# A change to a kernel

A Trainium2 kernel in raw Bass for eight cores. Each change is traced through the code before it is run; then its result is given, and at the end why.

## The inputs

From the reference program:

~~~python
D_MODEL = 1024
BATCH = 2
SEQ = 8192
DEPTH = 1
D_MIX = D_MODEL
CONF_WIDTH = D_MIX // 2
SCONV_WIDTH = D_MIX - CONF_WIDTH
CONF_KERNEL = 31
SCONV_KERNEL = 3
D_IN = 2 * CONF_WIDTH + 3 * SCONV_WIDTH
N_GROUPS = 4
EXPERTS_PER_GROUP = 4
N_EXPERTS = N_GROUPS * EXPERTS_PER_GROUP
TOP_K_IN_GROUP = 2
D_EXPERT = 256
D_PLE = 256
LN_EPS = 1e-5
ALPHA = (2.0 * DEPTH) ** 0.25
BETA = (8.0 * DEPTH) ** -0.25
def setup_inputs(seed: int = 0) -> dict:
    key = jax.random.key(seed)
    ks = jax.random.split(key, 32)
    f32 = jnp.float32
    nrm = lambda k, shape, s: jax.random.normal(k, shape, f32) * s
    L = DEPTH
    return {
        "x": nrm(ks[0], (BATCH, SEQ, D_MODEL), 1.0),
        "p": nrm(ks[1], (DEPTH, BATCH, SEQ, D_PLE), 1.0),
        "ln_in_g": 1.0 + nrm(ks[2], (D_MODEL,), 0.02),
        "ln_in_b": nrm(ks[3], (D_MODEL,), 0.02),
        "w_in": nrm(ks[4], (L, D_MODEL, D_IN), D_MODEL ** -0.5),
        "b_in": nrm(ks[5], (L, D_IN), 0.02),
        "conf_dw_w": nrm(ks[6], (L, CONF_KERNEL, CONF_WIDTH), CONF_KERNEL ** -0.5),
        "conf_dw_b": nrm(ks[7], (L, CONF_WIDTH), 0.02),
        "conf_ln_g": 1.0 + nrm(ks[8], (L, CONF_WIDTH), 0.02),
        "conf_ln_b": nrm(ks[9], (L, CONF_WIDTH), 0.02),
        "sc_w": nrm(ks[10], (L, SCONV_KERNEL, SCONV_WIDTH), SCONV_KERNEL ** -0.5),
        "sc_b": nrm(ks[11], (L, SCONV_WIDTH), 0.02),
        "w_out": nrm(ks[12], (L, D_MIX, D_MODEL), BETA * D_MIX ** -0.5),
        "b_out": nrm(ks[13], (L, D_MODEL), 0.02),
        "ln1_g": 1.0 + nrm(ks[14], (L, D_MODEL), 0.02),
        "ln1_b": nrm(ks[15], (L, D_MODEL), 0.02),
        "w_rg": nrm(ks[16], (L, D_MODEL, N_GROUPS), D_MODEL ** -0.5),
        "b_rg": nrm(ks[17], (L, N_GROUPS), 0.01),
        "w_re": nrm(ks[18], (L, D_MODEL, N_EXPERTS), D_MODEL ** -0.5),
        "b_re": nrm(ks[19], (L, N_EXPERTS), 0.01),
        "w_gate": nrm(ks[20], (L, N_EXPERTS, D_MODEL, D_EXPERT), D_MODEL ** -0.5),
        "w_up": nrm(ks[21], (L, N_EXPERTS, D_MODEL, D_EXPERT), D_MODEL ** -0.5),
        "w_down": nrm(ks[22], (L, N_EXPERTS, D_EXPERT, D_MODEL), BETA * D_EXPERT ** -0.5),
        "w_pg": nrm(ks[23], (L, D_MODEL, D_MODEL), D_MODEL ** -0.5),
        "b_pg": nrm(ks[24], (L, D_MODEL), 0.02),
        "w_pp": nrm(ks[25], (L, D_PLE, D_MODEL), BETA * D_PLE ** -0.5),
        "ln2_g": 1.0 + nrm(ks[26], (L, D_MODEL), 0.02),
        "ln2_b": nrm(ks[27], (L, D_MODEL), 0.02),
    }
~~~

## The kernel

This version passes the check below. Parts that the changes do not touch are left out, as marked.

~~~python
import contextlib
import numpy as np
import concourse.bass as bass
import concourse.mybir as mybir
from concourse.bass_utils import run_bass_kernel_spmd
F32 = mybir.dt.float32
I32 = mybir.dt.int32
BF16 = mybir.dt.bfloat16
AF = mybir.ActivationFunctionType
ALU = mybir.AluOpType
AX = mybir.AxisListType
NCORES = 8
SBUF0 = 16512
SBUF_SIZE = 212800
NT = 2048
HALO = 32
D = 1024
DIN = 2560
NE = 16
DE = 256
DPLE = 256
NSLOT = 128
NCLASS = 24
EPS = 1e-5
ALPHA = 2.0 ** 0.25
BIG = 1.0e30
PP_BIN = 0
PP_LNG = 20
PP_LNB = 28
PP_DWW = 36
PP_DWB = 160
PP_CLG = 164
PP_CLB = 168
PP_SCW = 172
PP_SCB = 184
PP_MASK = 188
PP_N = 189
R_LNIG, R_LNIB, R_L1G, R_L1B, R_L2G, R_L2B, R_BOUT, R_BPG, R_CDB = [i * 1024 for i in range(9)]
class SemBook:
    def __init__(self, nc, stack):
        self.nc = nc
        self.stack = stack
        self.by_name = {}
    def __call__(self, name):
        if name not in self.by_name:
            self.by_name[name] = self.nc.alloc_semaphore(name="s_" + name)
        return self.by_name[name]
class Turn:
    def __init__(self, sem):
        self.eng = None
        self.sem = sem
        self.n = 0
    def on(self, eng):
        self.eng = eng
        return self
    def step(self, ins):
        ins.then_inc(self.sem, 1)
        self.n += 1
    def sync(self):
        if self.n:
            self.eng.wait_ge(self.sem, self.n)
class Area:
    def __init__(self, nc, start, end):
        self.nc = nc
        self.at = SBUF0 + start
        self.end = SBUF0 + end
    def __call__(self, name, shape, dtype):
        size = 2 if dtype == BF16 else 4
        for n in shape[1:]:
            size *= n
        t = self.nc.alloc_sbuf_tensor_at(name, shape, dtype, offset=self.at)
        self.at += (size + 31) // 32 * 32
        assert self.at <= self.end, (name, self.at - SBUF0)
        return t
def build_nc():
    nc = bass.Bass("TRN2", target_bir_lowering=False)
    dt_in = lambda n, s: nc.dram_tensor(n, s, F32, kind="ExternalInput").ap()
# ... lines 78 to 95 left out
    out = nc.dram_tensor("out", [NT, D], F32, kind="ExternalOutput").ap()
    x1_dram = nc.dram_tensor("x1_spill", [NT, D], F32).ap()
    xh_dram = nc.dram_tensor("xh_spill", [NT + NSLOT, D], BF16).ap()
    y_dram = nc.dram_tensor("y_spill", [NT, D], F32).ap()
    g_dram = nc.dram_tensor("g_spill", [512, 4, 520], BF16).ap()
    flags_dram = nc.dram_tensor("flags_spill", [1, 16], I32).ap()
# ... lines 102 to 106 left out
    with contextlib.ExitStack() as st:
        sm = SemBook(nc, st)
        dve_in_order = Turn(sm("dve_in_order"))
        banks = [st.enter_context(nc.psum_tensor("pb%d" % i, [128, 512], F32)) for i in range(8)]
        def bkb(i):
            return banks[i][:].bitcast(BF16)
# ... lines 113 to 131 left out
        def ppc(c, n=1):
            return pps[:, c:c + n]
# ... lines 134 to 140 left out
        NRES = 5
# ... lines 142 to 156 left out
        G = one("G", [128, 16, 136], BF16)
# ... lines 158 to 198 left out
        JA = 20
# ... lines 200 to 203 left out
        hs = [slice(0, 512), slice(512, 1024)]
# ... lines 205 to 207 left out
        NSLOTS = 45
        def at_ct(p):
            return 8 * p + 8
        def at_out(g):
            return 8 * (g // 4) + 9 + g % 4
        def at_ln1(g):
            return 8 * (g // 4) + 13 + g % 4 if g < 12 else at_out(g) + 1
        def at_xt(g):
            return at_ln1(g) + 1
        def at_logit(g):
            return at_ln1(g) + 2
        def at_top(p):
            return (20, 28, 37, 40)[p]
        def tiles_at(k, slot_of, n=16):
            return [g for g in range(n) if slot_of(g) == k]
        def nproj(sl):
            return 2 if sl < 4 else 3
# ... lines 225 to 242 left out
        USE = {key: n for n, key in enumerate(use_order)}
        def bank_of(*key):
            return banks[USE[key] % 7]
        def free_sem(*key):
            return sm("bank_free%d" % (USE[key] % 7))
        def slab_cols(sl):
            return (sl * 256, 256) if sl < 4 else (1024 + (sl - 4) * 384, 384)
        def rows_of(dram, g, first=0):
            r0 = first + 512 * (g // 4)
            return dram[r0:r0 + 512, :].rearrange("(u q) d -> q u d", q=4)[g % 4]
# ... lines 253 to 256 left out
        def load_expert(eng, e_, part):
            wgu, wd = wslot[e_ % 12]
            if part == 0:
                eng.dma_start(out=wgu[:, :, 0:256], in_=w_gate[e_].rearrange("(dc p) f -> p dc f", p=128)).then_inc(
                    sm("w_exp%d" % (e_ % 12)), 16)
            elif part == 1:
                eng.dma_start(out=wgu[:, :, 256:512], in_=w_up[e_].rearrange("(dc p) f -> p dc f", p=128)).then_inc(
                    sm("w_exp%d" % (e_ % 12)), 16)
            else:
                eng.dma_start(out=wd[:], in_=w_down[e_].rearrange("(fc p) d -> p fc d", p=128)).then_inc(
                    sm("w_exp%d" % (e_ % 12)), 16)
        def mixer_sync(eng):
            def full(*key):
                eng.wait_ge(sm("bank_full"), USE[key] + 1)
# ... lines 271 to 335 left out
        def mixer_tensor(eng):
            def bank(*key):
                n = USE[key]
                if n >= 7:
                    eng.wait_ge(sm("bank_free%d" % (n % 7)), n // 7)
                return banks[n % 7]
            def transposes(tt):
                for j in range(4):
                    eng.wait_ge(sm("xcb_done"), 4 * tt + j + 1)
                for dc in range(8):
                    b = bank("x", tt, dc)[:].bitcast(BF16)
                    for j in range(4):
                        i_ = eng.transpose(b[:, j * 128:(j + 1) * 128], chunk(xcb[j], dc), idb[:])
                    i_.then_inc(sm("bank_full"), 1)
# ... lines 350 to 356 left out
            for k in range(NSLOTS):
# ... lines 358 to 388 left out
                for g in tiles_at(k, at_out):
# ... lines 390 to 399 left out
                    for h in range(2):
# ... lines 401 to 403 left out
                        for c in range(4):
                            eng.matmul(b[:, :], catA[:, c, qc], wob[:, c, hs[h]], start=False, stop=False)
                        eng.matmul(b[:, :], ones_b[0:33, :], brow_hl[:, hs[h]], start=False, stop=True).then_inc(
                            sm("bank_full"), 1)
                if tt < 4 and sl in (5, 6):
# ... lines 409 to 470 left out
        def mixer_scalar(eng):
            def full(*key):
                eng.wait_ge(sm("bank_full"), USE[key] + 1)
            def taps_of(j0, j1):
                for j in range(j0, j1):
                    i_ = eng.activation(wt_taps[:, :, j], wk[:], AF.Copy, bias=0.0, scale=mask32[:, j:j + 1])
                return i_
            def evacuate(tt):
                if tt >= 2:
                    full("pj", tt - 2, 7, 2)
                for dc in range(0, 8, 2 if tt == 0 else 1):
                    full("x", tt, dc)
                    i_ = eng.activation(xnT[tt % 2][:, dc, :], bank_of("x", tt, dc)[:].bitcast(BF16)[:, 0:512], AF.Identity,
                                        bias=ppc(PP_LNB + dc), scale=ppc(PP_LNG + dc))
                    i_.then_inc(free_sem("x", tt, dc), 1)
                    n = USE["x", tt, dc]
                    eng.wait_ge(sm("bank_free%d" % (n % 7)), n // 7 + 1)
                    eng.sem_inc(sm("xnT_done"), 1)
            eng.wait_ge(sm("xh_stats"), 1)
            eng.activation(rs_in[0:32, 16:17], mv_in[0:32, 16, 1:2], AF.Sqrt, bias=EPS, scale=1.0).then_inc(sm("xh_std"), 1)
            eng.wait_ge(sm("wk_in"), 32)
            taps_of(0, 4)
            eng.wait_ge(sm("x_stats"), 4)
            eng.activation(rs_in[:, 0:4], mv_in[:, 0:4, 1], AF.Sqrt, bias=EPS, scale=1.0).then_inc(sm("x_std"), 1)
            eng.wait_ge(sm("pps_in"), 16)
            full("xh")
# ... lines 497 to 503 left out
            for k in range(NSLOTS):
# ... lines 505 to 509 left out
                if tt < 4:
# ... lines 511 to 515 left out
                    if sl < 4:
                        eng.activation(sv[n % 3][:], bank_of("pj", tt, sl, 1)[:], AF.Sigmoid, bias=ppc(PP_BIN + 2 * i + 1),
                                       scale=1.0).then_inc(free_sem("pj", tt, sl, 1), 1)
                    else:
                        eng.activation(sv[n % 3][:], bank_of("pj", tt, sl, 1)[:], AF.Identity,
                                       bias=ppc(PP_BIN + 8 + 3 * i + 1), scale=1.0).then_inc(free_sem("pj", tt, sl, 1), 1)
                if tt == 0:
                    full("halo", sl)
                    if sl < 4:
                        if i >= 1:
                            eng.wait_ge(sm("glu_h1"), i)
                        eng.activation(htmp[0][:], bank_of("halo", sl)[:, 32:64], AF.Sigmoid, bias=ppc(PP_BIN + 2 * i + 1),
                                       scale=1.0).then_inc(sm("halo_sig"), 1)
                    else:
                        if i >= 1:
                            eng.wait_ge(sm("cv_h1"), i)
                        eng.activation(htmp[2][:], bank_of("halo", sl)[:, 32:64], AF.Identity, bias=ppc(PP_BIN + 8 + 3 * i + 1),
                                       scale=1.0).then_inc(sm("halo_v"), 1)
                for p in tiles_at(k, at_ct, 4):
                    if p >= 1:
                        full("o", 4 * p - 1, 1)
                    for i in range(4):
                        full("ct", p, i)
                        eng.activation(catA[:, i, :], bank_of("ct", p, i)[:], AF.Silu, bias=ppc(PP_CLB + i),
                                       scale=ppc(PP_CLG + i)).then_inc(free_sem("ct", p, i), 1)
                for p in tiles_at(k, at_top, 4):
                    eng.wait_ge(sm("dg_done"), p + 1)
                    eng.activation(exg[:], dg[:], AF.Exp, bias=0.0, scale=1.0).then_inc(sm("exg_done"), 1)
                    eng.wait_ge(sm("e21_in"), p + 1)
                    eng.activation(e21[:], e21[:], AF.Exp, bias=0.0, scale=1.0).then_inc(sm("e21_done"), 1)
                if sl == 5 and 1 <= tt <= 3:
                    g0 = 4 * (tt - 1)
                    eng.wait_ge(sm("mv1_done"), g0 + 4)
                    eng.activation(rs1[:, g0:g0 + 4], mv1[:, g0:g0 + 4, 1], AF.Sqrt, bias=EPS, scale=1.0).then_inc(sm("std1_done"), 4)
                for g in tiles_at(k, at_out):
                    if g >= 12:
                        eng.wait_ge(sm("mv1_done"), g + 1)
                        eng.activation(rs1[:, g:g + 1], mv1[:, g, 1:2], AF.Sqrt, bias=EPS, scale=1.0).then_inc(sm("std1_done"), 1)
                if sl == 5 and tt < 3:
                    g0 = 4 * (tt + 1)
                    eng.wait_ge(sm("x_stats"), g0 + 4)
                    eng.activation(rs_in[:, g0:g0 + 4], mv_in[:, g0:g0 + 4, 1], AF.Sqrt, bias=EPS, scale=1.0).then_inc(sm("x_std"), 1)
                if sl == 7 and tt < 4:
                    eng.wait_ge(sm("c_mv"), 4 * (tt + 1))
                    if tt >= 1:
                        eng.wait_ge(sm("c_norm"), 4 * tt)
                    eng.activation(crs[:], cmv[:, :, 1], AF.Sqrt, bias=EPS, scale=1.0).then_inc(sm("c_std"), 1)
                if sl == 7 and tt < 3:
                    evacuate(tt + 1)
# ... lines 565 to 575 left out
        def mixer_vector(eng):
            own = dve_in_order.on(eng)
            def seq(ins):
                own.step(ins)
                own.sync()
            def full(*key):
                eng.wait_ge(sm("bank_full"), USE[key] + 1)
            def freed(*key):
                n = USE[key]
                eng.wait_ge(sm("bank_free%d" % (n % 7)), n // 7 + 1)
            def x_stats(tt, j):
                g = tt * 4 + j
                eng.wait_ge(sm("rows_in%d" % j), 16 * (tt + 1))
                eng.bn_stats(sth[:, j, 0, :], xt4[:, j, 0:512])
                seq(eng.bn_stats(sth[:, j, 1, :], xt4[:, j, 512:1024]))
                eng.bn_aggr(mv_in[:, g, :], sth[:, j, :, :]).then_inc(sm("x_stats"), 1)
            def x_norm(tt):
                g0 = tt * 4
                eng.wait_ge(sm("x_std"), tt + 1)
                seq(eng.reciprocal(rs_in[:, g0:g0 + 4], rs_in[:, g0:g0 + 4]))
                for j in range(4):
                    g = g0 + j
                    eng.tensor_scalar(xcb[j], two(xt4[:, j, :]), mv_in[:, g, 0:1], rs_in[:, g:g + 1],
                                      ALU.subtract, ALU.mult).then_inc(sm("xcb_done"), 1)
            def taps(o, cv_, w, t_):
                return eng.scalar_tensor_tensor(o, cv_, ppc(w), t_, ALU.mult, ALU.add)
# ... lines 602 to 604 left out
            seq(eng.bn_stats(sth[0:32, 4, 1, :], xth[:, 512:1024]))
            eng.bn_aggr(mv_in[0:32, 16, :], sth[0:32, 4, :, :]).then_inc(sm("xh_stats"), 1)
            for j in range(4):
                x_stats(0, j)
# ... lines 609 to 615 left out
            for dc in range(1, 8, 2):
# ... lines 617 to 619 left out
                eng.tensor_scalar(xnT[0][:, dc, :], bank_of("x", 0, dc)[:].bitcast(BF16)[:, 0:512], ppc(PP_LNG + dc),
                                  ppc(PP_LNB + dc), ALU.mult, ALU.add).then_inc(free_sem("x", 0, dc), 1)
                freed("x", 0, dc)
                eng.sem_inc(sm("xnT_odd"), 1)
# ... lines 624 to 628 left out
            for k in range(NSLOTS):
# ... lines 630 to 641 left out
                if tt < 4 and sl < 4:
# ... lines 643 to 648 left out
                    eng.scalar_tensor_tensor(gl[n % 2][:, :, 8:136], quad(bank_of("pj", tt, sl, 0)[:]), ppc(PP_BIN + 2 * i),
                                             quad(sv[k % 3][:]), ALU.add, ALU.mult).then_inc(free_sem("pj", tt, sl, 0), 1)
                    freed("pj", tt, sl, 0)
                    eng.sem_inc(sm("sv_done"), 1)
                    if tt > 0:
                        eng.sem_inc(sm("glu_done"), 1)
                    else:
                        eng.wait_ge(sm("halo_sig"), i + 1)
                        eng.scalar_tensor_tensor(htmp[1][:], bank_of("halo", sl)[:, 0:32], ppc(PP_BIN + 2 * i), htmp[0][:],
                                                 ALU.add, ALU.mult).then_inc(free_sem("halo", sl), 1)
                        freed("halo", sl)
                        eng.sem_inc(sm("glu_h1"), 1)
# ... lines 661 to 663 left out
                if tt < 4 and sl >= 4:
# ... lines 665 to 670 left out
                    eng.scalar_tensor_tensor(cv[:, i % 2, :, 1:129], quad(bank_of("pj", tt, sl, 0)[:]), ppc(cb_),
                                             quad(sv[k % 3][:]), ALU.add, ALU.mult).then_inc(free_sem("pj", tt, sl, 0), 1)
                    freed("pj", tt, sl, 0)
                    eng.sem_inc(sm("sv_done"), 1)
# ... lines 675 to 698 left out
                if tt < 4 and sl in (5, 6):
                    for i in (2 * (sl - 5), 2 * (sl - 5) + 1):
# ... lines 701 to 705 left out
                        eng.tensor_tensor(cvo[:, :, 128 * i:128 * i + 128].rearrange("p s (r j) -> p r s j", r=4),
                                          bank_of("cv", tt, i)[:].rearrange("p (r s j) -> p r s j", r=4, s=4),
                                          bc_cb[:, 128 * i:128 * i + 128].rearrange("p (r j) -> p r j", r=4).unsqueeze(2).to_broadcast(
                                              [128, 4, 4, 32]), ALU.add).then_inc(free_sem("cv", tt, i), 1)
                    if sl == 6:
                        for i in range(4):
# ... lines 712 to 720 left out
                if k == 7:
                    eng.wait_ge(sm("b_const_in"), 176)
                    for part in (0, 32):
                        seq(eng.scalar_tensor_tensor(brow_f[part:part + 1, :], brow_f2[part:part + 1, :], ALPHA,
                                                     brow_f[part:part + 1, :], ALU.mult, ALU.add))
                        seq(eng.tensor_copy(brow_hl[part:part + 1, :], brow_f[part:part + 1, :]))
                    eng.tensor_tensor(brow_hl[32:33, :], brow_f[32:33, :], brow_hl[32:33, :], ALU.subtract).then_inc(
                        sm("brow_done"), 1)
                    eng.tensor_copy(tri_b[:], tri_f[:]).then_inc(sm("tri_done"), 1)
# ... lines 730 to 734 left out
                for g in tiles_at(k, at_out):
                    own.sync()
                    for h in range(2):
                        full("o", g, h)
                        eng.scalar_tensor_tensor(res[g % NRES][:, hs[h]], res[g % NRES][:, hs[h]], rs_in[:, g:g + 1],
                                                 bank_of("o", g, h)[:], ALU.mult, ALU.add).then_inc(free_sem("o", g, h), 1)
                    freed("o", g, 0)
                    eng.bn_stats(st1[:, g % 4, 0, :], res[g % NRES][:, 0:512])
                    freed("o", g, 1)
                    seq(eng.bn_stats(st1[:, g % 4, 1, :], res[g % NRES][:, 512:1024]))
                    eng.bn_aggr(mv1[:, g, :], st1[:, g % 4, :, :]).then_inc(sm("mv1_done"), 1)
                for g in tiles_at(k, at_ln1):
                    r_ = res[g % NRES]
# ... lines 748 to 754 left out
                    seq(eng.scalar_tensor_tensor(r_[:], r_[:], mv1[:, g, 0:1], bc_g1[:], ALU.subtract, ALU.mult))
                    eng.scalar_tensor_tensor(r_[:], r_[:], rs1[:, g:g + 1], bc_b1[:], ALU.mult, ALU.add).then_inc(
                        sm("x1_done"), 1)
                if tt < 3 and sl < 4:
# ... lines 759 to 761 left out
                for p in tiles_at(k, at_top, 4):
                    lgG = lg[p % 2][:, :, 0:4]
                    lgE4 = lg[p % 2][:, :, 4:20].rearrange("p a (g e) -> p a g e", g=4)
                    seq(eng.tensor_reduce(gmax[:], lgG, AX.X, ALU.max))
                    eng.tensor_tensor(dg[:], lgG, bc4(gmax), ALU.subtract).then_inc(sm("dg_done"), 1)
                    seq(eng.tensor_tensor(eq[:], lgG, bc4(gmax), ALU.is_equal))
                    seq(eng.tensor_tensor(eq[:], eq[:], prio, ALU.mult))
# ... lines 769 to 778 left out
                    seq(eng.tensor_reduce(m2_[:], le[:], AX.X, ALU.max))
                    eng.tensor_tensor(e21[:], m2_[:], m1[:], ALU.subtract).then_inc(sm("e21_in"), 1)
                    seq(eng.tensor_tensor(eq[:], le[:], bc4(m2_), ALU.is_equal))
                    seq(eng.tensor_tensor(eq[:], eq[:], prio, ALU.mult))
# ... lines 783 to 860 left out
            def full(*key):
                eng.wait_ge(sm("bank_full"), USE[key] + 1)
            def load_slab(s):
                c0, ncol = slab_cols(s % 8)
                if s >= 3:
                    b_ = s - 3
                    full("pj", b_ // 8, b_ % 8, nproj(b_ % 8) - 1)
                    if b_ < 8:
                        full("halo", b_)
                eng.dma_start(out=wslab[s % 3][:, :, 0:ncol], in_=w_in_v[:, :, c0:c0 + ncol]).then_inc(
                    sm("w_in%d" % (s % 3)), 16)
# ... lines 872 to 908 left out
        NYB = 3
# ... lines 910 to 912 left out
        PAIRS = [(a, b) for a in range(4) for b in range(a + 1, 4)]
        def expert_of(u):
            return 4 * (u // 12) + PAIRS[(u // 2) % 6][u % 2]
        def y_banks(i):
            return banks[4 + 2 * (i % 2)], banks[5 + 2 * (i % 2)]
        OV_PE, OV_ACT, OV_DVE = 13, 6, 9
        FB_PE, FB_ACT, FB_DVE = 49, 18, 33
        def load_flags(eng, name):
            eng.wait_ge(sm("flags_out"), 16)
            r = eng.alloc_register("fl_" + name)
            eng.reg_load(r, flags_dram[0:1, 0:1])
            return eng.snap(r)
        def experts_tensor(eng):
            def x_tr(i):
                eng.wait_ge(sm("xg_in%d" % (i % 4)), 16 * (i // 4 + 1))
                if i >= 1:
                    eng.wait_ge(sm("xT_done"), i)
                for dc in range(8):
                    i_ = eng.transpose(bkb(0)[:, dc * 128:(dc + 1) * 128], xg[i % 4][:, dc * 128:(dc + 1) * 128], idb[:])
                i_.then_inc(sm("xg_tr"), 1)
            def gate_up(u):
                e_ = expert_of(u)
                eng.wait_ge(sm("w_exp%d" % (e_ % 12)), 48 * (e_ // 12 + 1))
                eng.wait_ge(sm("xT_done"), u // 2 + 1)
                if u >= 2:
                    eng.wait_ge(sm("hid_done"), u - 1)
                if u >= 12 and u % 12 < 2:
                    eng.wait_ge(sm("ov_dve"), OV_DVE * (u // 12))
                for dc in range(8):
                    i_ = eng.matmul(banks[1 + u % 2][:, :], xT[(u // 2) % 2][:, dc, :], wslot[e_ % 12][0][:, dc, :],
                                    start=dc == 0, stop=dc == 7)
                i_.then_inc(sm("gu_done"), 1)
            def h_tr(u):
                eng.wait_ge(sm("hid_done"), u + 1)
                if u >= 1:
                    eng.wait_ge(sm("hT_done"), u)
                for fc in range(2):
                    i_ = eng.transpose(bkb(3)[:, fc * 128:(fc + 1) * 128], hid[u % 2][:, fc * 128:(fc + 1) * 128], idb[:])
                i_.then_inc(sm("h_tr"), 1)
# ... lines 952 to 968 left out
                def ov_gate_up(k):
                    e_ = 4 * g + k
                    if k >= 2:
                        eng.wait_ge(sm("ov_dve"), OV_DVE * g + 2 * (k - 2) + 1)
                    for dc in range(8):
                        i_ = eng.matmul(banks[1 + k % 2][:, :], xTo[:, dc, :], wslot[e_ % 12][0][:, dc, :], start=dc == 0, stop=dc == 7)
                    i_.then_inc(sm("ov_pe"), 1)
# ... lines 976 to 1063 left out
        def experts_scalar(eng):
            def x_copy(i):
                eng.wait_ge(sm("xg_tr"), i + 1)
                if i >= 2:
                    eng.wait_ge(sm("gu_done"), 2 * i - 2)
                eng.copy(xT[i % 2][:], bkb(0).rearrange("p (c t) -> p c t", c=8)).then_inc(sm("xT_done"), 1)
            def y_copy(i):
                eng.wait_ge(sm("down_done"), 2 * i + 2)
                if i >= NYB:
                    eng.wait_ge(sm("y_out%d" % (i % NYB)), 16 * (i // NYB))
                eng.copy(yb[i % NYB][:, 0:512], y_banks(i)[0][:]).then_inc(sm("y0_done"), 1)
# ... lines 1075 to 1077 left out
            for g in range(4):
                for i in range(6 * g, 6 * g + 6):
                    for u in (2 * i, 2 * i + 1):
                        eng.wait_ge(sm("gu_done"), u + 1)
                        if u >= 2:
                            eng.wait_ge(sm("hid_done"), u - 1)
                        eng.activation(sg[u % 2][:], banks[1 + u % 2][:, 0:256], AF.Silu, bias=0.0, scale=1.0).then_inc(
                            sm("silu_done"), 1)
                        if u % 2 == 0 and i + 1 < 6 * g + 6:
# ... lines 1087 to 1094 left out
                with eng.If(((flags >> g) & 1) != 0):
# ... lines 1096 to 1098 left out
                    for k in range(4):
# ... lines 1100 to 1102 left out
                        else:
                            eng.wait_ge(sm("ov_dve"), OV_DVE * g + 2 * (k - 2) + 1)
                        eng.activation(sg[k % 2][:], banks[1 + k % 2][:, 0:256], AF.Silu, bias=0.0, scale=1.0).then_inc(sm("ov_act"), 1)
                    eng.wait_ge(sm("ov_pe"), n + 13)
                    if g >= 1:
# ... lines 1108 to 1112 left out
            with eng.If(((flags >> 4) & 1) != 0):
                eng.wait_ge(sm("yo_out"), 64)
                for s in range(16):
# ... lines 1116 to 1118 left out
                    for e_ in range(NE):
                        eng.wait_ge(sm("fb_pe"), n + 3 * e_ + 2)
                        if e_ >= 1 or s >= 1:
                            eng.wait_ge(sm("fb_dve"), FB_DVE * s + 2 * e_ - 1)
                        eng.activation(sg[0][:], banks[1][:, 0:256], AF.Silu, bias=0.0, scale=1.0).then_inc(sm("fb_act"), 1)
                    eng.wait_ge(sm("fb_pe"), n + FB_PE)
                    eng.wait_ge(sm("fb_dve"), FB_DVE * (s + 1))
# ... lines 1126 to 1129 left out
            def h_copy(u):
                eng.wait_ge(sm("h_tr"), u + 1)
                if u >= 2:
                    eng.wait_ge(sm("down_done"), u - 1)
                eng.tensor_copy(hT[u % 2][:], bkb(3)[:, 0:256].rearrange("p (c t) -> p c t", c=2)).then_inc(sm("hT_done"), 1)
            def y_copy(i):
                eng.wait_ge(sm("down_done"), 2 * i + 2)
                if i >= NYB:
                    eng.wait_ge(sm("y_out%d" % (i % NYB)), 16 * (i // NYB))
                eng.tensor_copy(yb[i % NYB][:, 512:1024], y_banks(i)[1][:]).then_inc(sm("y1_done"), 1)
# ... lines 1140 to 1196 left out
        def experts_gpsimd(eng):
            def gather(i):
                if i >= 4:
                    eng.wait_ge(sm("xg_tr"), i - 3)
                eng.indirect_dma_start(out=xg[i % 4][:, :], out_offset=None, in_=xh_dram[:, :],
                                       in_offset=bass.IndirectOffsetOnAxis(ap=idx[:, i:i + 1], axis=0)).then_inc(
                                           sm("xg_in%d" % (i % 4)), 16)
            def gather_over(g):
                if g >= 1:
                    eng.wait_ge(sm("ov_pe"), OV_PE * g)
                eng.indirect_dma_start(out=xgo[:, :], out_offset=None, in_=xh_dram[:, :],
                                       in_offset=bass.IndirectOffsetOnAxis(ap=idx[:, 24 + g:25 + g], axis=0)).then_inc(
                                           sm("xgo_in"), 16)
            def scatter(i):
                eng.wait_ge(sm("y0_done"), i + 1)
                eng.wait_ge(sm("y1_done"), i + 1)
                eng.indirect_dma_start(out=y_dram[:, :], out_offset=bass.IndirectOffsetOnAxis(ap=idx[:, i:i + 1], axis=0),
                                       in_=yb[i % NYB][:, :], in_offset=None, bounds_check=NT - 1,
                                       oob_is_err=False).then_inc(sm("y_out%d" % (i % NYB)), 16)
            def scatter_over(g):
                eng.wait_ge(sm("ov_act"), OV_ACT * (g + 1))
                eng.wait_ge(sm("ov_dve"), OV_DVE * (g + 1))
                eng.indirect_dma_start(out=y_dram[:, :],
                                       out_offset=bass.IndirectOffsetOnAxis(ap=idx[:, 24 + g:25 + g], axis=0),
                                       in_=ybo[:, :], in_offset=None, bounds_check=NT - 1, oob_is_err=False).then_inc(sm("yo_out"), 16)
            eng.wait_ge(sm("zrow_out"), 16)
            for r_ in range(2):
                eng.wait_ge(sm("xh_out%d" % r_), 16 * 8)
            eng.wait_ge(sm("bank_full"), USE["counts",] + 1)
            eng.wait_ge(sm("idx_done"), 1)
# ... lines 1227 to 1230 left out
            for r_ in range(NRES):
                eng.wait_ge(sm("x1_out%d" % r_), 16 * (4 if r_ == 0 else 3))
            eng.wait_ge(sm("ybo_zero"), 1)
            for i in range(24):
# ... lines 1235 to 1259 left out
            for r_ in range(NYB):
                eng.wait_ge(sm("y_out%d" % r_), 128)
            eng.wait_ge(sm("yo_out"), 64)
            flags = load_flags(eng, "pool")
            with eng.If(((flags >> 4) & 1) != 0):
                eng.wait_ge(sm("ov_pe"), OV_PE * 4)
                def load_again(n):
                    e_ = n % 16
                    wgu, wd = wslot[n % 2]
                    if n >= 2:
                        eng.wait_ge(sm("fb_pe"), FB_PE * ((n - 2) // 16) + 3 * ((n - 2) % 16) + 4)
                    eng.dma_start(out=wgu[:, :, 0:256], in_=w_gate[e_].rearrange("(dc p) f -> p dc f", p=128)).then_inc(
                        sm("fb_w%d" % (n % 2)), 16)
                    eng.dma_start(out=wgu[:, :, 256:512], in_=w_up[e_].rearrange("(dc p) f -> p dc f", p=128)).then_inc(
                        sm("fb_w%d" % (n % 2)), 16)
                    eng.dma_start(out=wd[:], in_=w_down[e_].rearrange("(fc p) d -> p fc d", p=128)).then_inc(
                        sm("fb_w%d" % (n % 2)), 16)
                for s in range(16):
                    if s >= 1:
                        eng.wait_ge(sm("fb_pe"), FB_PE * (s - 1) + 1)
                    eng.dma_start(out=xgo[:], in_=rows_of(xh_dram, s)).then_inc(sm("fb_x"), 16)
                    for e_ in range(NE):
                        load_again(16 * s + e_)
                    eng.wait_ge(sm("fb_act"), FB_ACT * (s + 1))
                    eng.wait_ge(sm("fb_dve"), FB_DVE * (s + 1))
                    eng.dma_start(out=rows_of(y_dram, s), in_=ybo[:]).then_inc(sm("fb_out"), 16)
                eng.wait_ge(sm("fb_out"), 256)
            eng.sem_inc(sm("y_final"), 1)
        early = Area(nc, 79872, 129024)
        p16 = early("p16", [128, 16, DPLE], BF16)
        wpp = early("wpp", [128, 2, D], BF16)
        bc_g2 = early("bc_g2", [128, 1024], F32)
        bc_b2 = early("bc_b2", [128, 1024], F32)
        pT = early("pT", [128, 16, 2, 128], BF16)
        NX1 = NRES
        x1r = [early("x1r%d" % i, [128, 1024], F32) for i in range(NX1)]
        NPP = 12
        pp_ = Area(nc, 129024, 178176)
        ppv = [pp_("ppv%d" % i, [128, 1024], F32) for i in range(NPP)]
        NYR = 12
        yin = Area(nc, 12288, 61440)
        yr = [yin("yr%d" % i, [128, 1024], F32) for i in range(NYR)]
        late = Area(nc, 178176, SBUF_SIZE)
        N3 = 3
        rb = [late("rb%d" % i, [128, 1024], BF16) for i in range(N3)]
        rT = [late("rT%d" % i, [128, 8, 128], BF16) for i in range(N3)]
        gt = [late("gt%d" % i, [128, 1024], F32) for i in range(2)]
        st2 = late("st2", [128, 16, 2, 6], F32)
        mv2 = late("mv2", [128, 16, 2], F32)
        rs2 = late("rs2", [128, 16], F32)
        TURNS = 16 + 11
        def tile_of(turn, late_):
            g = turn - late_
            return g if 0 <= g < 16 else None
        R_, RB, TR, RT, MM, GP, STD2, OB = 1, 2, 3, 4, 5, 6, 6, 10
        def pp_bank(u):
            return banks[u % 6] if u < 2 * NPP else banks[4 + u % 2]
        def last_sync(eng):
            eng.wait_ge(sm("down_done"), 24)
            eng.wait_ge(sm("ov_pe"), OV_PE * 2)
            eng.dma_start(out=bc_g2[:], in_=rows[:, R_L2G:R_L2G + 1024].partition_broadcast(128)).then_inc(sm("c_const_in"), 16)
            eng.dma_start(out=bc_b2[:], in_=rows[:, R_L2B:R_L2B + 1024].partition_broadcast(128)).then_inc(sm("c_const_in"), 16)
            for r_ in range(NRES):
                eng.wait_ge(sm("x1_out%d" % r_), 16 * (4 if r_ == 0 else 3))
            for g in range(NX1):
                eng.dma_start(out=x1r[g][:, :], in_=x1_dram[g * 128:(g + 1) * 128, :]).then_inc(sm("res_in%d" % g), 16)
            eng.wait_ge(sm("y_final"), 1)
            for turn in range(TURNS):
                g = tile_of(turn, 0)
                if g is not None:
                    gr = slice(g * 128, (g + 1) * 128)
                    if g >= NYR:
                        eng.wait_ge(sm("out_done%d" % (g - NYR)), 16)
                    if g >= 4:
                        eng.wait_ge(sm("r_done"), g - 3)
                    eng.dma_start(out=yr[g % NYR][:, :], in_=y_dram[gr, :]).then_inc(sm("rows_in%d" % (g % 4)), 16)
                    if g >= NX1:
                        eng.wait_ge(sm("r_done"), g - NX1 + 1)
                        eng.dma_start(out=x1r[g % NX1][:, :], in_=x1_dram[gr, :]).then_inc(sm("res_in%d" % (g % NX1)), 16)
                g = tile_of(turn, OB)
                if g is not None:
                    eng.wait_ge(sm("ob_done"), g + 1)
                    eng.dma_start(out=out[g * 128:(g + 1) * 128, :], in_=yr[g % NYR][:, :]).then_inc(
                        sm("out_done%d" % min(g, 4)), 16)
            for k in range(5):
                eng.wait_ge(sm("out_done%d" % k), 16 if k < 4 else 192)
        def last_tensor(eng):
            def p_times(u):
                g, h = divmod(u, 2)
                if 6 <= u < 2 * NPP:
                    eng.wait_ge(sm("pp_even" if u % 2 == 0 else "pp_odd"), u // 2 - 2)
                if u == 2 * NPP:
                    eng.wait_ge(sm("pp_even"), NPP)
                    eng.wait_ge(sm("pp_odd"), NPP)
# ... lines 1354 to 1375 left out
            for turn in range(TURNS):
# ... lines 1377 to 1385 left out
                if g is not None:
# ... lines 1387 to 1390 left out
                    for h in range(2):
# ... lines 1392 to 1394 left out
                        for dc in range(8):
                            eng.matmul(b[:, :], rT[g % N3][:, dc, :], wob[:, dc, hs[h]], start=dc == 0, stop=False)
                        eng.matmul(b[:, :], ones_b[0:1, :], brow_b[0:1, hs[h]], start=False, stop=True).then_inc(
                            sm("rg_done"), 1)
                g = tile_of(turn, GP)
                if g is not None and g < 16 - NPP:
                    p_times(2 * (g + NPP))
                    p_times(2 * (g + NPP) + 1)
        def last_scalar(eng):
            for u in range(0, 2 * NPP, 2):
                eng.wait_ge(sm("pp_mm"), u + 1)
                eng.copy(ppv[u // 2][:, hs[0]], pp_bank(u)[:]).then_inc(sm("pp_even"), 1)
            for turn in range(TURNS):
                g = tile_of(turn, RB)
                if g is not None:
                    eng.wait_ge(sm("r_done"), g + 1)
                    if g >= N3:
                        eng.wait_ge(sm("r_tr"), g - N3 + 1)
                    eng.copy(rb[g % N3][:], yr[g % NYR][:]).then_inc(sm("rb_done"), 1)
                g = tile_of(turn, RT)
                if g is not None:
                    eng.wait_ge(sm("r_tr"), g + 1)
                    if g >= N3:
                        eng.wait_ge(sm("rg_done"), 2 * (g - N3) + 2)
                    eng.copy(rT[g % N3][:], bkb(6 + g % 2).rearrange("p (c t) -> p c t", c=8)).then_inc(sm("rT_done"), 1)
                g = tile_of(turn, MM)
                if g is not None:
                    for h in range(2):
                        eng.wait_ge(sm("rg_done"), 2 * g + h + 1)
                        if g >= 2:
                            eng.wait_ge(sm("gp_done"), 2 * (g - 2) + h + 1)
                            eng.wait_ge(sm("add_done"), 2 * (g - 2) + h + 1)
                        eng.activation(gt[g % 2][:, hs[h]], banks[2 * (g % 2) + h][:], AF.Sigmoid, bias=0.0, scale=1.0).then_inc(
                            sm("gate_done"), 1)
                g = tile_of(turn, GP)
                if g is not None and g < 16 - NPP:
                    for h in range(2):
                        u = 2 * (g + NPP) + h
                        eng.wait_ge(sm("pp_mm"), u + 1)
                        eng.wait_ge(sm("gp_done"), 2 * g + h + 1)
                        eng.copy(ppv[g][:, hs[h]], pp_bank(u)[:]).then_inc(sm("pp_late"), 1)
                g = tile_of(turn, STD2)
                if g is not None and g % 4 == 3:
                    eng.wait_ge(sm("mv2_done"), g + 1)
                    eng.activation(rs2[:, g - 3:g + 1], mv2[:, g - 3:g + 1, 1], AF.Sqrt, bias=EPS, scale=1.0).then_inc(sm("std2_done"), 1)
        def last_vector(eng):
            own = dve_in_order.on(eng)
            for q in range(4):
                eng.wait_ge(sm("p_tr"), q + 1)
                eng.tensor_copy(pT[:, 4 * q:4 * q + 4, :, :].rearrange("p g c t -> p (g c t)"), bkb(6 + q % 2)[:, :]).then_inc(sm("pT_done"), 1)
            for u in range(1, 2 * NPP, 2):
                eng.wait_ge(sm("pp_mm"), u + 1)
                eng.tensor_copy(ppv[u // 2][:, hs[1]], pp_bank(u)[:]).then_inc(sm("pp_odd"), 1)
            eng.wait_ge(sm("c_const_in"), 32)
            for turn in range(TURNS):
                g = tile_of(turn, R_)
                if g is not None:
                    r_ = yr[g % NYR]
                    eng.wait_ge(sm("res_in%d" % (g % NX1)), 16 * (g // NX1 + (5 if g % NX1 == 0 else 4)))
                    eng.wait_ge(sm("rows_in%d" % (g % 4)), 64 + 16 * (g // 4 + 1))
                    eng.scalar_tensor_tensor(r_[:], x1r[g % NX1][:], ALPHA, r_[:], ALU.mult, ALU.add).then_inc(sm("r_done"), 1)
                g = tile_of(turn, GP)
                if g is not None:
                    r_ = yr[g % NYR]
                    for h in range(2):
                        eng.wait_ge(sm("gate_done"), 2 * g + h + 1)
                        if g < NPP:
                            eng.wait_ge(sm("pp_even" if h == 0 else "pp_odd"), g + 1)
                        else:
                            eng.wait_ge(sm("pp_late"), 2 * (g - NPP) + h + 1)
                        eng.tensor_tensor(gt[g % 2][:, hs[h]], gt[g % 2][:, hs[h]], ppv[g % NPP][:, hs[h]], ALU.mult).then_inc(
                            sm("gp_done"), 1)
                    eng.wait_ge(sm("rb_done"), g + 1)
                    for h in range(2):
                        eng.wait_ge(sm("gp_done"), 2 * g + h + 1)
                        eng.tensor_tensor(r_[:, hs[h]], r_[:, hs[h]], gt[g % 2][:, hs[h]], ALU.add).then_inc(sm("add_done"), 1)
                    for h in range(2):
                        eng.wait_ge(sm("add_done"), 2 * g + h + 1)
                        i_ = eng.bn_stats(st2[:, g, h, :], r_[:, hs[h]])
                    own.step(i_)
                    own.sync()
                    eng.bn_aggr(mv2[:, g, :], st2[:, g, :, :]).then_inc(sm("mv2_done"), 1)
                g = tile_of(turn, OB)
                if g is not None:
                    r_ = yr[g % NYR]
                    if g % 4 == 0:
                        eng.wait_ge(sm("std2_done"), g // 4 + 1)
                        own.step(eng.reciprocal(rs2[:, g:g + 4], rs2[:, g:g + 4]))
                        own.sync()
                    own.step(eng.scalar_tensor_tensor(r_[:], r_[:], mv2[:, g, 0:1], bc_g2[:], ALU.subtract, ALU.mult))
                    own.sync()
                    eng.scalar_tensor_tensor(r_[:], r_[:], rs2[:, g:g + 1], bc_b2[:], ALU.mult, ALU.add).then_inc(sm("ob_done"), 1)
        with nc.Block() as block:
            @block.sync
            def _(eng):
                mixer_sync(eng)
                last_sync(eng)
            @block.tensor
            def _(eng):
                mixer_tensor(eng)
                experts_tensor(eng)
                last_tensor(eng)
            @block.scalar
            def _(eng):
                mixer_scalar(eng)
                experts_scalar(eng)
                last_scalar(eng)
            @block.vector
            def _(eng):
                mixer_vector(eng)
                experts_vector(eng)
                last_vector(eng)
            @block.gpsimd
            def _(eng):
                mixer_gpsimd(eng)
                experts_gpsimd(eng)
    return nc
_NC_CACHE = {}
def _prep_inputs(inp):
    f = lambda a: np.ascontiguousarray(np.asarray(a, dtype=np.float32))
    x = f(inp["x"])
    p = f(inp["p"])[0]
    w_in = f(inp["w_in"])[0]
    b_in = f(inp["b_in"])[0]
    perm = []
    for i in range(4):
        perm += list(range(i * 128, (i + 1) * 128)) + list(range(512 + i * 128, 512 + (i + 1) * 128))
    for i in range(4):
        perm += list(range(1536 + i * 128, 1536 + (i + 1) * 128))
# ... lines 1524 to 1550 left out
    shared = {
# ... lines 1552 to 1556 left out
        "wrow": wrow.reshape(128, 576), "mask": np.tile(np.eye(32, dtype=np.float32), (4, 1)),
# ... lines 1558 to 1579 left out
def kernel(**inputs):
    if "nc" not in _NC_CACHE:
        _NC_CACHE["nc"] = build_nc()
    nc = _NC_CACHE["nc"]
    maps = _prep_inputs(inputs)
    res = run_bass_kernel_spmd(nc, maps, core_ids=list(range(NCORES)))
    outs = [np.asarray(r["out"], dtype=np.float32) for r in res.results]
    full = np.stack(outs, axis=0).reshape(2, 4 * NT, D)
    return full
~~~

## The check

Each version is built for the chip and then run in the instruction-level simulator with its race detector on. The run must end, and the outputs must be finite and agree with the reference within bounds. A version can fail by a data race, a semaphore race, a deadlock, NaN or inf, wrong values, a read of memory that it has not written, or a refusal by the build. The simulator fills memory that was never written with NaN and refuses most reads of bytes that still belong to an earlier tile.

## Change 1, to the kernel above

~~~diff
--- before.py
+++ after.py
@@ -1296,22 +1296,26 @@
         NPP = 12
         pp_ = Area(nc, 129024, 178176)
         ppv = [pp_("ppv%d" % i, [128, 1024], F32) for i in range(NPP)]
-        NYR = 12
+        NYR = 14
         yin = Area(nc, 12288, 61440)
-        yr = [yin("yr%d" % i, [128, 1024], F32) for i in range(NYR)]
+        yr = [yin("yr%d" % i, [128, 1024], F32) for i in range(12)]
         late = Area(nc, 178176, SBUF_SIZE)
+        yr += [late("yr%d" % i, [128, 1024], F32) for i in range(12, NYR)]
         N3 = 3
         rb = [late("rb%d" % i, [128, 1024], BF16) for i in range(N3)]
         rT = [late("rT%d" % i, [128, 8, 128], BF16) for i in range(N3)]
         gt = [late("gt%d" % i, [128, 1024], F32) for i in range(2)]
-        st2 = late("st2", [128, 16, 2, 6], F32)
-        mv2 = late("mv2", [128, 16, 2], F32)
+        sq = [late("sq%d" % i, [128, 1024], BF16) for i in range(2)]
+        sum2 = late("sum2", [128, 16], F32)
+        nm2 = late("nm2", [128, 16], F32)
+        nm32 = late("nm32", [128, 16], F32)
+        var2 = late("var2", [128, 16], F32)
         rs2 = late("rs2", [128, 16], F32)
-        TURNS = 16 + 11
+        TURNS = 16 + 13
         def tile_of(turn, late_):
             g = turn - late_
             return g if 0 <= g < 16 else None
-        R_, RB, TR, RT, MM, GP, STD2, OB = 1, 2, 3, 4, 5, 6, 6, 10
+        R_, RB, TR, RT, MM, GP, SUM, NM, SQ, OB = 1, 2, 3, 4, 5, 6, 6, 7, 8, 12
         def pp_bank(u):
             return banks[u % 6] if u < 2 * NPP else banks[4 + u % 2]
         def last_sync(eng):
@@ -1433,10 +1437,21 @@
                         eng.wait_ge(sm("pp_mm"), u + 1)
                         eng.wait_ge(sm("gp_done"), 2 * g + h + 1)
                         eng.copy(ppv[g][:, hs[h]], pp_bank(u)[:]).then_inc(sm("pp_late"), 1)
-                g = tile_of(turn, STD2)
-                if g is not None and g % 4 == 3:
-                    eng.wait_ge(sm("mv2_done"), g + 1)
-                    eng.activation(rs2[:, g - 3:g + 1], mv2[:, g - 3:g + 1, 1], AF.Sqrt, bias=EPS, scale=1.0).then_inc(sm("std2_done"), 1)
+                g = tile_of(turn, SQ)
+                if g is not None:
+                    eng.wait_ge(sm("nm_done"), g + 1)
+                    eng.activation(sq[1][:], yr[g % NYR][:], AF.Square, bias=nm32[:, g:g + 1], scale=2.0 ** -5,
+                                   accum_out=var2[:, g:g + 1]).then_inc(sm("var_done"), 1)
+                    eng.wait_ge(sm("var_done"), g + 1)
+                    if g % 4 == 3:
+                        eng.activation(rs2[:, g - 3:g + 1], var2[:, g - 3:g + 1], AF.Sqrt, bias=EPS, scale=1.0).then_inc(sm("std2_done"), 1)
+                g = tile_of(turn, SUM)
+                if g is not None:
+                    eng.wait_ge(sm("add_done"), 2 * g + 2)
+                    if g >= 1:
+                        eng.wait_ge(sm("sum_done"), g)
+                    eng.activation(sq[0][:], yr[g % NYR][:], AF.Identity, bias=0.0, scale=1.0, accum_out=sum2[:, g:g + 1]).then_inc(
+                        sm("sum_done"), 1)
         def last_vector(eng):
             own = dve_in_order.on(eng)
             for q in range(4):
@@ -1468,12 +1483,11 @@
                     for h in range(2):
                         eng.wait_ge(sm("gp_done"), 2 * g + h + 1)
                         eng.tensor_tensor(r_[:, hs[h]], r_[:, hs[h]], gt[g % 2][:, hs[h]], ALU.add).then_inc(sm("add_done"), 1)
-                    for h in range(2):
-                        eng.wait_ge(sm("add_done"), 2 * g + h + 1)
-                        i_ = eng.bn_stats(st2[:, g, h, :], r_[:, hs[h]])
-                    own.step(i_)
-                    own.sync()
-                    eng.bn_aggr(mv2[:, g, :], st2[:, g, :, :]).then_inc(sm("mv2_done"), 1)
+                g = tile_of(turn, NM)
+                if g is not None:
+                    eng.wait_ge(sm("sum_done"), g + 1)
+                    eng.tensor_scalar(nm2[:, g:g + 1], sum2[:, g:g + 1], -1.0 / 1024, None, ALU.mult)
+                    eng.tensor_scalar(nm32[:, g:g + 1], sum2[:, g:g + 1], -1.0 / 32768, None, ALU.mult).then_inc(sm("nm_done"), 1)
                 g = tile_of(turn, OB)
                 if g is not None:
                     r_ = yr[g % NYR]
@@ -1481,7 +1495,7 @@
                         eng.wait_ge(sm("std2_done"), g // 4 + 1)
                         own.step(eng.reciprocal(rs2[:, g:g + 4], rs2[:, g:g + 4]))
                         own.sync()
-                    own.step(eng.scalar_tensor_tensor(r_[:], r_[:], mv2[:, g, 0:1], bc_g2[:], ALU.subtract, ALU.mult))
+                    own.step(eng.scalar_tensor_tensor(r_[:], r_[:], nm2[:, g:g + 1], bc_g2[:], ALU.add, ALU.mult))
                     own.sync()
                     eng.scalar_tensor_tensor(r_[:], r_[:], rs2[:, g:g + 1], bc_b2[:], ALU.mult, ALU.add).then_inc(sm("ob_done"), 1)
         with nc.Block() as block:
~~~

### Trace

1. Hunks in order:
   - Allocation: NYR goes from 12 to 14, and yr12 and yr13 come first in `late`. st2 and mv2 go; sq[0..1], sum2, nm2, nm32 and var2 are added. TURNS becomes 29, OB 12, and SUM, NM, SQ are 6, 7, 8.
   - `last_scalar`: the Sqrt at STD2 is replaced by an SQ block (nm_done, var_done, std2_done) and a SUM block (add_done, sum_done).
   - `last_vector`: bn_stats and bn_aggr leave; an NM block with two `tensor_scalar` is added.
   - OB: subtract of mv2 becomes add of nm2.

2. Space. `late` spans 178176 to 212800, 34624 bytes. The sum is yr 8192, rb 6144, rT 6144, gt 8192, sq 4096 and five [128,16] F32 tiles of 64 each, 320: 33088. That leaves 1536 bytes, so the assert holds. yr0..yr11 fill 12288 to 61440 exactly (49152 bytes).

3. Do the shifted buffers collide with earlier users of that range? rb, rT, gt and sq are first written by ScalarE after `r_done`. That follows `rows_in`, whose DMAs are issued after sync's `wait_ge(sm("y_final"), 1)`. yr12 is loaded at sync turn 12, also after y_final. y_final follows the y_out and yo_out waits; the scatters wait on y0_done, y1_done, ov_act and ov_dve, and the fallback on its own fb waits. So expert work is finished by then. The old layout ended at 199616; the new one reaches 211264, inside the range that `late` already declared. The placement of the constants is in unprinted lines.

4. Slot reuse. Sync turn 14 loads g=14 into yr[0] after `out_done0` >= 16; that store is issued at turn 12. Turn 15 loads g=15 after out_done1, issued at turn 13. Each wait is on a store issued two turns earlier by the same queue, so sync does not wait for a later instruction of its own. Each increment has a semaphore of its own: out_done0..3 take tiles 0..3, and out_done4 takes twelve tiles, 192, as the final loop expects. The last OB is at turn 27, below TURNS 29.

5. Can the new chain deadlock? For tile g: GP on VectorE at turn g+6 gives add_done 2g+2. ScalarE SUM at turn g+6 waits for that and gives sum_done g+1. VectorE NM at g+7 waits sum_done g+1. ScalarE SQ at g+8 waits nm_done g+1.
   - First trip: SUM 0 at turn 6, NM 0 at 7, SQ 0 at 8, and SQ 3 at 11 gives std2_done 1. OB 0 at VectorE turn 12 waits for 1.
   - Middle: at ScalarE turn 11, SQ 3 needs nm_done 4 (VectorE turn 10) and SUM 5 needs add_done 12 (VectorE turn 11). VectorE turn 11 needs gate_done of tile 5 (ScalarE turn 10) and sum_done 5 (SUM 4, turn 10).
   - Sync at turn 12 waits ob_done 1 from VectorE turn 12, which needs only loads up to g=11.
   - Last: SQ 15 at turn 23 gives std2_done 4, and OB 12 at turn 24 waits for it.

   Every wait points to an earlier turn, or to an earlier place in the same turn, so no cycle forms.

6. Is `sq` overwritten while in flight? sq[0] of tile g is written after `wait_ge(sm("sum_done"), g)`, so its predecessor has finished. sq[1] is followed by `wait_ge(sm("var_done"), g + 1)` before the next SQ. Both scratch tiles are ordered by explicit waits.

7. Is the same-engine read of var2 fresh? The Trainium skill's VectorE page warns that an accumulator output used by the next operation is read stale without a semaphore. Here the Sqrt over `var2[:, g-3:g+1]` follows the wait for var_done g+1, and the three older columns were waited for in earlier trips. The semaphore is there.

8. nm2 has no increment of its own: could OB read it early? The next VectorE instruction, writing nm32, increments nm_done. The Trainium skill calls the VectorE queue strict FIFO and says the next operation does not start until the pipe empties (one that is not held starts earlier), and the nm32 write comes later still. OB at g%4==0 waits std2_done g//4+1, which ScalarE raises after nm_done g+4, covering four columns of nm2. The other three tiles of the group are behind that same wait. `x_stats` uses the same shape: one increment on the second of two bn_stats covers both.

9. Removing the bn_stats block drops VectorE's own waits on add_done and own.sync. Who now orders the adds before OB rewrites `r_`? ScalarE SUM waits add_done 2g+2, then sum_done, nm_done, var_done, std2_done, then OB. The same chain finishes the SUM and SQ reads of yr[g] before OB overwrites it; the rb read was finished by `rb_done` at GP. The reused gt slot is still guarded by `add_done` at MM. A closed write-after-read on every reader.

10. Values. sum2 = sum of r. nm2 = -sum/1024 = -mean. nm32 = -sum/32768 = -mean/32. Square((r/32) - mean/32) summed over 1024 elements is sum (r-mean)^2/1024, the variance. Sqrt(var+EPS), reciprocal, and (r + nm2)*g2*rs2 + b2 match the former result. The accumulator adds fp32 results, as the Trainium skill's activation-table page states, so the bf16 output of sq does not touch the sums. nm_done and var_done each have one incrementing engine, so their thresholds are unambiguous.

11. Operands. yr, nm32 and sq are SBUF, bias is a [128,1] F32 pointer and var2 is F32; ScalarE accepts these. `tensor_scalar` uses an immediate and None as the second scalar with one operation. The out-of-place first write of sum2, nm2, nm32 and var2 precedes each read, by column. PSUM banks are untouched by the new code.

12. last_tensor is partly left out; its printed lines use rT, wob, the pp and rg semaphores and no removed name.

13. Weighing. No fault was met. The riskiest new access is OB's in-place write of yr[g] while ScalarE's SQ reads it, closed by `wait_ge(sm("std2_done"), g // 4 + 1)` behind the var_done wait; next is nm2 without an increment, closed by the following nm_done. Remaining doubt is the unprinted placement of constants and the builder's view of accum_out. The forecast is that the version passes.

Verdict before the run: it passes the check (chance of passing: 87 in 100).

### Result

The version passed the check. It also gave the right result on a Trainium2 chip.

## Why change 1 passed

A near version deadlocked:

~~~text
DeadlockException: Deadlock detected!
simulate(): machine quiescent with 5 timeline(s) still parked — deadlock:
  Core 0: ACT waits for an instruction of its own.
  The program has branches, so an instruction said to be still to come may never run.
  Core 0: ACT is stuck at I-11865 (EventSemaphore, just before kernel.py:1445): s_sq_done (Sem245) is 1 and must be >= 2. ACT I-11866 (Activation, kernel.py:1445) would add 1, but comes 1 instruction after this wait, on the same engine; 30 more instructions would add to it.
[cut]
~~~

From that version to this one:

~~~diff
--- before.py
+++ after.py
@@ -1306,5 +1306,5 @@
         rT = [late("rT%d" % i, [128, 8, 128], BF16) for i in range(N3)]
         gt = [late("gt%d" % i, [128, 1024], F32) for i in range(2)]
-        sq = late("sq", [128, 1024], BF16)
+        sq = [late("sq%d" % i, [128, 1024], BF16) for i in range(2)]
         sum2 = late("sum2", [128, 16], F32)
         nm2 = late("nm2", [128, 16], F32)
@@ -1312,9 +1312,9 @@
         var2 = late("var2", [128, 16], F32)
         rs2 = late("rs2", [128, 16], F32)
-        TURNS = 16 + 12
+        TURNS = 16 + 13
         def tile_of(turn, late_):
             g = turn - late_
             return g if 0 <= g < 16 else None
-        R_, RB, TR, RT, MM, GP, SUM, NM, SQ, OB = 1, 2, 3, 4, 5, 6, 6, 7, 7, 11
+        R_, RB, TR, RT, MM, GP, SUM, NM, SQ, OB = 1, 2, 3, 4, 5, 6, 6, 7, 8, 12
         def pp_bank(u):
             return banks[u % 6] if u < 2 * NPP else banks[4 + u % 2]
@@ -1438,20 +1438,19 @@
                         eng.wait_ge(sm("gp_done"), 2 * g + h + 1)
                         eng.copy(ppv[g][:, hs[h]], pp_bank(u)[:]).then_inc(sm("pp_late"), 1)
+                g = tile_of(turn, SQ)
+                if g is not None:
+                    eng.wait_ge(sm("nm_done"), g + 1)
+                    eng.activation(sq[1][:], yr[g % NYR][:], AF.Square, bias=nm32[:, g:g + 1], scale=2.0 ** -5,
+                                   accum_out=var2[:, g:g + 1]).then_inc(sm("var_done"), 1)
+                    eng.wait_ge(sm("var_done"), g + 1)
+                    if g % 4 == 3:
+                        eng.activation(rs2[:, g - 3:g + 1], var2[:, g - 3:g + 1], AF.Sqrt, bias=EPS, scale=1.0).then_inc(sm("std2_done"), 1)
                 g = tile_of(turn, SUM)
                 if g is not None:
                     eng.wait_ge(sm("add_done"), 2 * g + 2)
                     if g >= 1:
-                        eng.wait_ge(sm("sq_done"), 2 * g)
-                    eng.activation(sq[:], yr[g % NYR][:], AF.Identity, bias=0.0, scale=1.0, accum_out=sum2[:, g:g + 1]).then_inc(
-                        sm("sq_done"), 1)
-                g = tile_of(turn, SQ)
-                if g is not None:
-                    eng.wait_ge(sm("nm_done"), g + 1)
-                    eng.wait_ge(sm("sq_done"), 2 * g + 1)
-                    eng.activation(sq[:], yr[g % NYR][:], AF.Square, bias=nm32[:, g:g + 1], scale=2.0 ** -5,
-                                   accum_out=var2[:, g:g + 1]).then_inc(sm("sq_done"), 1)
-                    if g % 4 == 3:
-                        eng.wait_ge(sm("sq_done"), 2 * g + 2)
-                        eng.activation(rs2[:, g - 3:g + 1], var2[:, g - 3:g + 1], AF.Sqrt, bias=EPS, scale=1.0).then_inc(sm("std2_done"), 1)
+                        eng.wait_ge(sm("sum_done"), g)
+                    eng.activation(sq[0][:], yr[g % NYR][:], AF.Identity, bias=0.0, scale=1.0, accum_out=sum2[:, g:g + 1]).then_inc(
+                        sm("sum_done"), 1)
         def last_vector(eng):
             own = dve_in_order.on(eng)
@@ -1487,5 +1486,5 @@
                 g = tile_of(turn, NM)
                 if g is not None:
-                    eng.wait_ge(sm("sq_done"), 2 * g + 1)
+                    eng.wait_ge(sm("sum_done"), g + 1)
                     eng.tensor_scalar(nm2[:, g:g + 1], sum2[:, g:g + 1], -1.0 / 1024, None, ALU.mult)
                     eng.tensor_scalar(nm32[:, g:g + 1], sum2[:, g:g + 1], -1.0 / 32768, None, ALU.mult).then_inc(sm("nm_done"), 1)
~~~

The weakest place is the statistics chain on ScalarE, where two activations run per tile and the first feeds the second through VectorE.

In the near version one tile `sq` and one count `sq_done` served both. SUM stood before SQ in the turn and waited `sq_done` >= 2g; SQ followed, one turn later than SUM for the same tile. So at turn 7 SUM of tile 1 waited for 2, while the second increment was SQ of tile 0, placed after it in the same turn. The message reports this wait: `s_sq_done` "is 1 and must be >= 2". The ACT I-11866 that it names, at line 1445, is the SUM of tile 1 that the wait guards; it "comes 1 instruction after this wait, on the same engine". SQ of tile 0 is among the "30 more instructions" behind it.

The rule, from the message and the code: an engine cannot pass a wait that only its own later instruction satisfies.

The passing version splits the scratch into `sq[0]` and `sq[1]`. Besides `add_done`, SUM waits only `eng.wait_ge(sm("sum_done"), g)`, met by SUM of the previous turn; SQ waits `nm_done` g+1, given at VectorE turn g+7 while SQ stands at g+8. SQ is also printed before SUM and no longer shares its count. With OB at 12, `std2_done` for tiles 0 to 3 comes from SQ 3 at turn 11.

The trace in hindsight. Step 5 decided it: it ran SUM, NM, SQ and OB by turn and found each wait earlier; step 6 closed the scratch by its two own waits. Recounted: 33088 bytes of 34624, 1536 left; last OB at turn 27 of 29; `nm_done` 4 at VectorE turn 10; `out_done4` twelve tiles, 192. No step that the verdict rests on is false, but step 4's "Each increment has a semaphore of its own" holds only for tiles 0 to 3, since `out_done4` is shared by the other twelve. Step 3 left the placement of constants to unprinted lines and step 12 left parts of `last_tensor`; the run met no fault from either. The doubt about `accum_out` is settled: the build took it and the chip result was right. Step 8 leans on VectorE order for `nm2` and leaves out that the page it cites says the pipe flush does not fence data; the detector reported nothing there.

To carry over. When one counting semaphore serves two instructions of different tiles on one engine in a software-pipelined loop, write out that engine's order for the first two turns and check that each wait's count comes from instructions already issued.
